# A change to a kernel

A Trainium2 kernel in raw Bass. Each change is traced through the code before it is run; then its result is given, and at the end why.

## The inputs

From the reference program:

~~~python
D_MODEL = 1024
BATCH = 1
SEQ = 256
DEPTH = 1
GRID_W = 64
CTX_LEN = 256
BLK = 128
WINDOW = 128
ROPE_BASE = 10000.0
EPS = 1e-6
NEG = -1e30
A_HEADS = 8
A_KV = 2
A_DH = 64
B_GROUPS = 4
B_DG = 64
B_CHUNK = 128
C_HEADS = 4
C_DQ = 32
C_DV = 64
D_MIX = A_HEADS * A_DH + B_GROUPS * B_DG + C_HEADS * C_DV
OFF_AQ = 0
OFF_AK = OFF_AQ + A_HEADS * A_DH
OFF_AV = OFF_AK + A_KV * A_DH
OFF_BU = OFF_AV + A_KV * A_DH
OFF_BV = OFF_BU + B_GROUPS * B_DG
OFF_CQ = OFF_BV + B_GROUPS * B_DG
OFF_CK = OFF_CQ + C_HEADS * 2 * C_DQ
OFF_CV = OFF_CK + C_HEADS * 2 * C_DQ
D_IN = OFF_CV + C_HEADS * C_DV
MOE_GROUPS = 4
MOE_PER_GROUP = 4
N_EXPERTS = MOE_GROUPS * MOE_PER_GROUP
MOE_TOPK = 2
D_EXPERT = 512
DEPTH_2 = 2
HEAD_DIM = 64
ROPE_DIM = HEAD_DIM // 4
ROPE_THETA = 500000.0
Q_BLOCK = 128
NEG_INF = -1e30
RMS_EPS = 1e-6
NSA_HEADS = 4
NSA_CMP_LEN = 32
NSA_CMP_STRIDE = 16
NSA_CMP_HIDDEN = 128
NSA_SEL_LEN = 64
NSA_SEL_TOPK = 16
NSA_WINDOW = 512
NSA_FORCE_SCORE = 1e4
FOX_HEADS = 6
def setup_inputs(seed=0):
    out = dict(first_inputs(seed))
    for name, value in second_inputs(seed + 1).items():
        if name != "x":
            out[name + "_2"] = value
    return out
def setup_inputs(seed=0):
    import zlib
    import numpy as np
    out = dict(_drawn_inputs(seed))
    spreads = {}
    factors = {'b_ada': 6.269,
     'g_mix': 8.0,
     'sink': 8.0,
     'bs_tok': 8.0,
     'g_tok': 8.0,
     'lam_q1': 64.0,
     'lam_k1': 8.0,
     'lam_q2': 8.0,
     'lam_k2': 8.0,
     'g_sub': 64.0,
     'g_ffn': 8.0,
     'b_rg': 8.0,
     'b_re': 27.483,
     'g_final': 106.017,
     'norm_g_2': 10.852,
     'nsa_cmp_pe_2': 64.0,
     'ada_b_2': 5.283,
     'nsa_cmp_w1_2': 3.788,
     'nsa_cmp_w2_2': 3.224,
     'fox_f_bias_2': 3.517}
    for name, (base, spread) in spreads.items():
        noise = np.random.default_rng([zlib.crc32(name.encode()), seed]).standard_normal(out[name].shape)
        drawn = base * np.exp(spread * noise) if base else spread * noise
        out[name] = jnp.asarray(drawn.astype(out[name].dtype))
    for name, factor in factors.items():
        out[name] = (out[name] * factor).astype(out[name].dtype)
    return out
~~~

## The kernel

This version passes the check below. Parts that the changes do not touch are left out, as marked.

~~~python
from contextlib import ExitStack
import numpy as np
import concourse.bass as bass
from concourse import mybir
F32 = mybir.dt.float32
F32R = mybir.dt.float32r
BF16 = mybir.dt.bfloat16
ACT = mybir.ActivationFunctionType
ALU = mybir.AluOpType
AX = mybir.AxisListType
P = 128
S = 256
# ... lines 13 to 21 left out
B_G, B_D = 4, 64
C_H, C_Q, C_V = 4, 32, 64
OFF_AQ, OFF_AK, OFF_AV, OFF_BU, OFF_BV, OFF_CQ, OFF_CK, OFF_CV, D_IN = 0, 512, 640, 768, 1024, 1280, 1536, 1792, 2048
# ... lines 25 to 30 left out
LAYERS = 2
# ... lines 32 to 60 left out
    at, n = {}, 0
    for name, width in fields:
        at[name] = slice(n, n + width)
        n += width
    return at, n
S1, S1_W = columns([("c", 8), ("cc", 8), ("c2", 8), ("gmix", 8), ("gffn", 8), ("bada", 48 + 72 * LAYERS), ("wr", 160), ("br", 20),
                    ("sink", 8), ("lam", 128), ("gtok", 256), ("gsub", 64), ("ws", 512), ("bs", 4)])
# ... lines 68 to 73 left out
        self.up = (sem, 1)
    def at(self, k=0, layer=0):
        return self.sem, layer * self.per + (k + 1)
def bass_network(nc, W, AD, x_in, ctx_in, s1_in, s2_in, k1_in, masks_in, gf_in, out):
    with ExitStack() as ctx:
# ... lines 79 to 95 left out
        s1 = sb("s1", [P, S1_W])
# ... lines 97 to 115 left out
        PS = ctx.enter_context(nc.psum_tensor("PS", [P, 8, 512], F32))
# ... lines 117 to 129 left out
        pj = z(0, 4096).rearrange("p (t n) -> p t n", t=2)
# ... lines 131 to 207 left out
        def half_sum(pe, v, bank, e=0):
            vv = v - PE_HALVES
            pe.wait_ge(ada_used, e * 4 + (2 * vv + 2))
            if vv >= 2:
                pe.wait_ge(ada_out.sem, e * 2 + (vv - 1))
            for c in range(4):
                ins = nc.tensor.matmul(PS[:, bank, c:c + 1], acc[:, v % 2, c * P:(c + 1) * P], ones[:, 0:1],
                                       start=True, stop=True)
            ins.then_inc(*ada_sum.up)
        def half_out(dve, v, bank, e=0):
            dve.wait_ge(ada_sum.sem, e * 2 + (v - PE_HALVES + 1))
            b0 = S1["bada"].start
            if isinstance(e, int):
                dst = mod1[:, 4 * v:4 * v + 4] if v < B1_HALVES else mod2[:, 4 * (v - B1_HALVES):4 * (v - B1_HALVES) + 4]
                bias = s1[:, b0 + 4 * v:b0 + 4 * v + 4]
            else:
                dst = mod2[:, bass.ds(e * 8 + 4 * (v - B1_HALVES), 4)]
                bias = s1[:, bass.ds(e * 8 + (b0 + 4 * v), 4)]
            nc.vector.tensor_tensor(dst, PS[:, bank, 0:4], bias, ALU.add).then_inc(*ada_out.up)
# ... lines 227 to 410 left out
        def hidden_pe(pe, n, c0, E0, h0, moe, row_at, lo_at=None):
# ... lines 412 to 418 left out
            def body(g, e):
# ... lines 420 to 422 left out
                if moe:
                    pe.wait_ge(h_made, h0 + e * 2 + g)
                    half_sum(pe, EARLY_HALVES - 2 + g, 2 * (1 - g % 2), e)
# ... lines 426 to 428 left out
            if moe:
                half_sum(pe, N_HALVES - 1, 0)
# ... lines 431 to 445 left out
        def hidden_dve(dve, n, c0, E0, h0, moe):
            def body(g, e):
# ... lines 448 to 453 left out
                dve_lo(dve, g, h0, e)
                if moe:
                    half_out(dve, v - 1, 2 * (1 - g % 2), e)
                    half_steps(dve, v, 1, e)
                conv_lo(dve, c + 2 + RING, E0 + e * 2)
            conv_lo(dve, c0 + RING, E0)
            dve_h(dve, 0, h0, moe)
            conv_lo(dve, c0 + 1 + RING, E0)
            dve_lo(dve, 0, h0)
            hidden_loop(dve, n, body)
            if moe:
                half_out(dve, N_HALVES - 1, 0)
        N1, N3 = Norm("n1", 3), Norm("n3", 2, stats_only=True)
        proj_mm, proj_out, rope_a, rope_c, t1_mm, t1_out = (
            sig(n) for n in ("proj_mm", "proj_out", "rope_a", "rope_c", "t1_mm", "t1_out"))
        s_mm, negmax, exp_done, p_turned, pt_out, pv_done, o_out = (
            sig(f"b1_{n}") for n in ("scores", "negmax", "exp", "p_turned", "pt_out", "pv", "o_out"))
        sink_sum, sink_exp, lam_sum, lam_exp, gelu_done, var_done, vn_scale, vn_done, gm_mm, yb_done, yc_var, yc_scale = (
            sig(n) for n in ("sink_sum", "sink_exp", "lam_sum", "lam_exp", "gelu_done", "var_done", "vn_scale", "vn_done",
                             "gm_mm", "yb_done", "yc_var", "yc_scale"))
        y1_turned, y1_hi, y1_lo, y1_half = sig("y1_turned"), sig("y1_hi"), sig("y1_lo"), sig("y1_half")
        def out_product(pe, c, e, half_done):
            for w in range(4):
                u = unit(pe, c + w, e)
                for tiles in ((0, 1),) if w < 3 else ((0,), (1,)):
                    for kk in range(2):
                        ins = rows_product(u, kk, hhi[:, 2 * w + kk], hlo[:, 2 * w + kk], 4, w + kk == 0, w + kk == 4, False, tiles)
                    if tiles == (0,):
                        ins.then_inc(*half_done.up)
                ins.then_inc(unit_used, 1)
        router_hi, router_lo, logits, route_d, route_a, gates_done, gt_mm, gt_out, gb_mm, gb_out = (
            sig(n) for n in ("router_hi", "router_lo", "logits", "route_d", "route_a", "gates_done", "gt_mm", "gt_out",
                             "gb_mm", "gb_out"))
        cond_done = sig("cond_done")
        xc_tok = z(0, 2048).rearrange("p (t n) -> p t n", t=2)
        crow = z(2048, 2048)
        xcn = z(4096, 2048).rearrange("p (t n) -> p t n", t=2)
        zhi, zlo = zr[:, 0], zr[:, 1]
        nm1, nms, den1, rd1 = sm[:, 0:32], sm[:, 32:48], sm[:, 48:80], sm[:, 80:112]
        lsum, lexp, lam, nsink, stmp, vstat, gsub8 = (sm[:, 112:114], sm[:, 114:116], sm[:, 116:117], sm[:, 120:128],
                                                      sm[:, 128:144], sm[:, 144:168], sm[:, 192:256])
        IN_UNITS = [(OFF_AK, 0), (OFF_AQ, None), (OFF_AQ + 256, None), (OFF_BU, None), (OFF_BV, None), (OFF_CQ, None),
                    (OFF_CK, 256), (OFF_CV, 512)]
        EARLY_UNITS = 6
        CTX_UNITS = [u_ for u_, (_, c_) in enumerate(IN_UNITS) if c_ is not None]
        FILL = {}
        for u_, (_, c_) in enumerate(IN_UNITS):
            for src_ in (("c", "x") if c_ is not None else ("x",)):
                FILL[u_, src_] = len(FILL)
        TURNS = [(pc[:, :, 0:P], ak[:, 0:256], 1.0), (pj[:, :, OFF_AK:OFF_AK + P], ak[:, 256:512], 1.0)]
        TURNS += [(pj[:, :, P * b:P * b + P], aq[:, b], A_D ** -0.5) for b in range(4)]
        for b_ in range(2):
            TURNS += [(pc[:, :, 256 + P * b_:256 + P * b_ + P], ck[:, b_, 0:256], 1.0),
                      (pj[:, :, OFF_CK + P * b_:OFF_CK + P * b_ + P], ck[:, b_, 256:512], 1.0),
                      (pj[:, :, OFF_CQ + P * b_:OFF_CQ + P * b_ + P], cq[:, b_], C_Q ** -0.5)]
        PASSES = 32
        def bc(ap, shape):
            return ap.unsqueeze(len(shape) - 1).to_broadcast(shape)
        def mid(ap, shape):
            return ap.unsqueeze(1).to_broadcast(shape)
        def rope(eng, ops, x, cos, sin, tmp):
            x1, x2 = x
            t1, t2, t3, t4 = tmp
            ops.tensor_tensor(t1, x1, cos, ALU.mult)
            ops.tensor_tensor(t2, x2, sin, ALU.mult)
            ops.tensor_tensor(t3, x1, sin, ALU.mult)
            ops.tensor_tensor(t4, x2, cos, ALU.mult)
            eng.drain()
            ops.tensor_tensor(x1, t1, t2, ALU.subtract)
            return ops.tensor_tensor(x2, t3, t4, ALU.add)
        def a_scores(p):
            t, j = (p % 16) // 8, p % 8
            if p < 16:
                r = slice(64 * (j % 2), 64 * (j % 2) + 64)
                kv = j % 2
                v = [pc[:, c, P + 64 * kv:P + 64 * kv + 64] for c in range(2)]
                v += [pj[:, c, OFF_AV + 64 * kv:OFF_AV + 64 * kv + 64] for c in range(2)]
                return aq[r, j // 2, t * P:(t + 1) * P], ak[r, :], v
            r, h = slice(32 * (j % 4), 32 * (j % 4) + 32), j // 2
            v = [pc[:, c, 512 + 64 * h:512 + 64 * h + 64] for c in range(2)]
# ... lines 534 to 543 stand in the diff
        def gates_pe(pe):
            pe.wait_ge(*gates_done.at(0))
            for t in range(NT):
                ins = nc.tensor.transpose(PS[0:NE, 3, t * P:(t + 1) * P], sm[:, 40 + NE * t:40 + NE * t + NE], ident)
            ins.then_inc(*gt_mm.up)
            pe.wait_ge(*gt_out.at(0))
            for i in range(NE // 2):
                if i >= 2:
                    pe.wait_ge(*gb_out.at(i - 2))
                for j in range(2):
                    e = 2 * i + j
                    ins = nc.tensor.matmul(PS[:, 2 + i % 2, j * 256:(j + 1) * 256], ident[0:NE, e:e + 1].to_broadcast([NE, P]),
                                           gateT[0:NE, :], start=True, stop=True)
                ins.then_inc(*gb_mm.up)
            pe.wait_ge(*gb_out.at(NE // 2 - 1))
        def gates_act(act):
            act.wait_ge(*gt_mm.at(0))
            nc.scalar.activation(gateT[0:NE, :], PS[0:NE, 3, 0:256], ACT.Copy).then_inc(*gt_out.up)
            for i in range(NE // 2):
                act.wait_ge(*gb_mm.at(i))
                nc.scalar.activation(gb[:, 512 * i:512 * i + 512], PS[:, 2 + i % 2], ACT.Copy).then_inc(*gb_out.up)
        def route_dve(dve):
            code4 = s_code
            L4, E16 = L[:, :, 0:4], L[:, :, 4:20]
            a = [sm[:, 80 + 8 * i:88 + 8 * i].rearrange("p (t n) -> p t n", t=2) for i in range(12)]
            m = [sm[:, 176 + 2 * i:178 + 2 * i] for i in range(12)]
            prod = sm[:, 208:240].rearrange("p (t g j) -> p t g j", t=2, g=MG)
            s4 = [P, 2, 4]
            def best(x, top, mask, eq, cm):
                nc.vector.tensor_reduce(top, x, AX.X, ALU.max)
                dve.drain()
                nc.vector.tensor_tensor(eq, x, bc(top, s4), ALU.is_ge)
                dve.drain()
                nc.vector.tensor_tensor(eq, eq, mid(code4, s4), ALU.mult)
                dve.drain()
                nc.vector.tensor_reduce(cm, eq, AX.X, ALU.max)
                dve.drain()
                nc.vector.tensor_tensor(mask, eq, bc(cm, s4), ALU.is_equal)
                dve.drain()
            dve.wait_ge(*logits.at(0))
            nc.vector.tensor_tensor(L, PS[:, 6, 0:64].rearrange("p (t n) -> p t n", t=2)[:, :, 0:20],
                                    mid(s1[:, S1["br"]], [P, 2, 20]), ALU.add)
            dve.drain()
            best(L4, m[0], a[0], a[1], m[1])
            nc.vector.tensor_tensor(a[2], L4, bc(m[0], s4), ALU.subtract).then_inc(*route_d.up)
            nc.vector.tensor_tensor(prod, E16.rearrange("p t (g j) -> p t g j", g=MG), bc(a[0], [P, 2, 4, 4]), ALU.mult)
            dve.drain()
            nc.vector.tensor_reduce(a[4], prod.rearrange("p t g j -> p t j g"), AX.X, ALU.add)
            dve.drain()
            best(a[4], m[2], a[5], a[6], m[3])
            nc.vector.scalar_tensor_tensor(a[7], a[5], NEG, a[4], ALU.mult, ALU.add)
            dve.drain()
            best(a[7], m[4], a[8], a[9], m[5])
            nc.vector.tensor_tensor(m[6], m[4], m[2], ALU.subtract).then_inc(*route_d.up)
            dve.wait_ge(*route_a.at(1))
            nc.vector.tensor_reduce(m[8], a[3], AX.X, ALU.add)
            nc.vector.tensor_scalar(m[9], m[7], 1.0, None, ALU.add)
            dve.drain()
            nc.vector.tensor_tensor(m[10], m[8], m[9], ALU.mult)
            dve.drain()
            nc.vector.reciprocal(m[8], m[10])
            dve.drain()
            nc.vector.tensor_tensor(m[9], m[8], m[7], ALU.mult)
            dve.drain()
            nc.vector.tensor_tensor(a[5], a[5], bc(m[8], s4), ALU.mult)
            nc.vector.tensor_tensor(a[8], a[8], bc(m[9], s4), ALU.mult)
            dve.drain()
            nc.vector.tensor_tensor(a[5], a[5], a[8], ALU.add)
            dve.drain()
            for t in range(NT):
                ins = nc.vector.tensor_tensor(gates[:, t], bc(a[0][:, t], [P, 4, 4]), mid(a[5][:, t], [P, 4, 4]), ALU.mult)
            ins.then_inc(*gates_done.up)
        def route_act(act):
            for i, (src, dst) in enumerate(((96, 104), (188, 190))):
                n = 8 if i == 0 else 2
                act.wait_ge(*route_d.at(i))
                nc.scalar.activation(sm[:, dst:dst + n], sm[:, src:src + n], ACT.Exp).then_inc(*route_a.up)
        s_code = k1[:, K1["code"]][:, 0:4]
        def pe_block1(pe):
            pe.wait_ge(small_in, 32)
            pe.wait_ge(*cond_done.at(0))
            for v in range(PE_HALVES):
                if v >= 2:
                    pe.wait_ge(*ada_rows_out.at(v - 2))
                for i in range(2):
                    pe.wait_ge(ada_landed[i], 16 * (v + 1))
                    for k in range(4):
                        n = 4 * i + k
                        ins = nc.tensor.matmul(PS[0:2, 6 + v % 2, :], cs[:, n:16:8], ada[:, i, 512 * k:512 * k + 512],
                                               start=n == 0, stop=n == 7)
                    ins.then_inc(ada_used_pe, 1)
            norm_pe(pe, N1, 0, 0, xn, range(4))
            pe.wait_ge(*ada_rows_out.at(PE_HALVES - 1))
            for c in range(16):
                ins = nc.tensor.transpose(PS[:, 6, 2 * c:2 * c + 2], crow[0:2, c * P:(c + 1) * P], ident[0:2, 0:2])
            ins.then_inc(*ada_cols.up)
            pe.wait_ge(*mod_ready.at(0))
            norm_pe(pe, N1, 1, 0, xcn, range(4, 8))
            pe.wait_ge(*N1.lo.at(7))
            for u in range(EARLY_UNITS):
                both = unit(pe, u)
                for src in ("c", "x"):
                    if (u, src) not in FILL:
                        continue
                    f = FILL[u, src]
                    if f >= 6:
                        pe.wait_ge(*proj_out.at(f - 6))
                    xh, xl = (hhi, hlo) if src == "x" else (zhi, zlo)
# ... lines 652 to 658 stand in the diff
                    ins = nc.tensor.transpose(PS[:, bank, t * P:(t + 1) * P], src[:, t], ident)
                ins.then_inc(*t1_mm.up)
            pe.wait_ge(*proj_out.at(FILL[EARLY_UNITS - 1, "x"]))
            for i in range(6):
                if i == 1:
                    pe.wait_ge(*rope_a.at(0))
                if i >= 4:
                    pe.wait_ge(*t1_out.at(i - 4))
# ... lines 667 to 678 stand in the diff
                if i < PASSES:
                    q, k, _ = a_scores(i)
                    if i >= 2:
                        pe.wait_ge(*exp_done.at(i - 2))
                    if i == 16:
                        pe.wait_ge(*t1_out.at(len(TURNS) - 1))
                    if i < 16:
                        nc.tensor.matmul(PS[:, i % 2], idb[:, :], masks[:, i // 8], start=True, stop=False)
                    nc.tensor.matmul(PS[:, i % 2], q, k, start=i >= 16, stop=True).then_inc(*s_mm.up)
                if 1 <= i <= PASSES:
                    p = i - 1
                    pe.wait_ge(*exp_done.at(p))
                    if p >= 2:
                        pe.wait_ge(*pt_out.at(p - 2))
                    for c in range(4):
                        ins = nc.tensor.transpose(PS[:, 2 + p % 2, c * P:(c + 1) * P], pr[:, p % 2, c * P:(c + 1) * P], ident)
                    ins.then_inc(*p_turned.up)
                if i >= 2:
                    p = i - 2
                    pe.wait_ge(*pt_out.at(p))
                    if p == 8:
                        pe.wait_ge(*yb_done.at(0))
                    if p % 8 == 0 and p >= 16:
                        pe.wait_ge(*o_out.at(p // 8 - 2))
                    v = a_scores(p)[2]
                    for c in range(4):
                        ins = nc.tensor.matmul(PS[:, 4 + (p // 8) % 2, 64 * (p % 8):64 * (p % 8) + 64],
# ... lines 706 to 712 stand in the diff
                    u, src, tile = D_TURNS[i]
                    if tile == 0 and i:
                        pe.wait_ge(*proj_out.at(FILL[u, src] - 1))
                    xh, xl = (hhi, hlo) if src == "x" else (zhi, zlo)
# ... lines 717 to 722 stand in the diff
                        pe.wait_ge(*rope_c.at(0))
                    else:
                        pe.wait_ge(*t1_out.at(i - C_TURN0 + 5))
                    turn_pair(i - C_TURN0 + 6, 7)
            pe.wait_ge(*o_out.at(3))
            turn(pe, y1_turned, xn, 0, DC)
            gate_pe(pe, N1, 0, 0, 4)
            pe.wait_ge(*N1.row.at(0))
            pe.wait_ge(*ada_out.at(EARLY_HALVES - 2 - PE_HALVES))
            pe.wait_ge(*y1_lo.at(3))
            out_product(pe, 8, 0, y1_half)
            norm_pe(pe, N1, 2, 0, xn, NB)
            gate_pe(pe, N1, 1, 0, 2)
            pe.wait_ge(*N1.lo.at(11))
            pe.wait_ge(*router_lo.at(0))
            for t in range(NT):
                for k in range(DC):
                    ts = slice(t * P, (t + 1) * P)
                    ins = mm3(PS[:, 6, 32 * t:32 * t + 20], hhi[:, k, ts], hlo[:, k, ts], rh[:, k], rl[:, k], k == 0, k == DC - 1)
            ins.then_inc(*logits.up)
            hidden_pe(pe, MOE_GROUPS, B1_UNITS, 0, 0, True, N1.row.at(1))
        def act_block1(act):
            act.wait_ge(small_in, 32)
            nc.scalar.activation(cs[:, :], s1[:, 0:24], ACT.Silu).then_inc(*cond_done.up)
            w0 = S1["wr"].start
            nc.scalar.activation(rh[:, :, :], s1[:, w0:w0 + 160].rearrange("p (k n) -> p k n", k=8),
                                 ACT.Copy).then_inc(*router_hi.up)
            act.wait_ge(x_landed, 32)
            norm_act(act, N1, 0, 0, xs, xn)
            norm_act_ctx(act)
            for v in range(PE_HALVES):
                act.wait_ge(ada_used_pe, 2 * v + 2)
                nc.scalar.activation(crow[0:2, 512 * v:512 * v + 512], PS[0:2, 6 + v % 2, :], ACT.Copy).then_inc(*ada_rows_out.up)
            spread_act(act, N1, 0, 0, hhi, mod1[:, 0:8], range(4), am)
            spread_act(act, N1, 1, 0, zhi, modc[:, 0:8], range(4, 8), am2)
            for u in range(RING):
                conv_hi(act, u)
            for u in range(EARLY_UNITS):
                for src in ("c", "x"):
                    if (u, src) in FILL:
                        if src == "c":
                            act.wait_ge(*proj_mm.at(CTX_UNITS.index(u)))
                            dst = pc[:, :, IN_UNITS[u][1]:IN_UNITS[u][1] + 256]
                        else:
                            act.wait_ge(unit_used, u + 1)
                            dst = pj[:, :, IN_UNITS[u][0]:IN_UNITS[u][0] + 256]
                        nc.scalar.activation(dst, PS[:, FILL[u, src] % 6].rearrange("p (t n) -> p t n", t=2),
                                             ACT.Copy).then_inc(*proj_out.up)
                conv_hi(act, u + RING)
                if u == 4:
                    act.drain()
                    uv = pj[:, :, OFF_BU:OFF_CQ]
                    nc.scalar.activation(uv, uv, ACT.Gelu_apprx_tanh).then_inc(*gelu_done.up)
            def turned_out(i, bank):
                _, dst, scale = TURNS[i]
                act.wait_ge(*t1_mm.at(i))
                nc.scalar.activation(dst, PS[:, bank, 0:256], ACT.Copy, scale=scale).then_inc(*t1_out.up)
            for i in range(6):
                turned_out(i, i % 4)
            act.wait_ge(*lam_sum.at(0))
            nc.scalar.activation(lexp, lsum, ACT.Exp).then_inc(*lam_exp.up)
            for i in range(PASSES + 1):
                if i < PASSES:
                    act.wait_ge(*negmax.at(i))
                    if i >= 2:
                        act.wait_ge(*p_turned.at(i - 2))
                    bias = nms[:, i:i + 1] if i < 16 else nm1[:, i:i + 1]
                    nc.scalar.activation(pr[:, i % 2], PS[:, i % 2], ACT.Exp, bias=bias,
                                         accum_out=den1[:, i:i + 1]).then_inc(*exp_done.up)
                if i >= 1:
                    p = i - 1
                    act.wait_ge(*p_turned.at(p))
                    if p >= 2:
                        act.wait_ge(*pv_done.at(p - 2))
                    nc.scalar.activation(pt[:, p % 2], PS[:, 2 + p % 2], ACT.Copy).then_inc(*pt_out.up)
                if D_TURNS.get(i - 1, (0, 0, 0))[2]:
                    u, src, _ = D_TURNS[i - 1]
                    o = IN_UNITS[u]
                    act.wait_ge(*(proj_mm.at(CTX_UNITS.index(u)) if src == "c" else (unit_used, u + 1)))
                    dst = pc[:, :, o[1]:o[1] + 256] if src == "c" else pj[:, :, o[0]:o[0] + 256]
# ... lines 803 to 805 left out
                if C_TURN0 < i <= C_TURN0 + 6:
                    turned_out(i - 1 - C_TURN0 + 6, 7)
# ... lines 808 to 830 left out
        def pool_block1(pool):
# ... lines 832 to 841 left out
            for t in range(NT):
                x = pj[:, t, 0:640].rearrange("p (h f s n) -> p h f s n", h=10, f=2, s=2)
# ... lines 844 to 852 left out
            for t in range(NT):
                x = pj[:, t, OFF_CQ:OFF_CV].rearrange("p (h f s n) -> p h f s n", h=16, f=2, s=2)
# ... lines 855 to 866 left out
            def gate_hidden(g, e):
                pool.wait_ge(silu_done, e * 2 + (g + 1))
                if g:
                    pool.wait_ge(h_made, e * 2 + g)
                a = (g // 2) * 256
                w = gb[:, a:a + 256] if isinstance(e, int) else gb[:, bass.ds(e * 256 + a, 256)]
                nc.gpsimd.tensor_tensor(hg, hs, mid(w, [P, 2, 256]), ALU.mult).then_inc(gated, 1)
            pool.wait_ge(*gb_out.at(NE // 2 - 1))
            gate_hidden(0, 0)
            hidden_loop(pool, MOE_GROUPS, gate_hidden)
            norm_pool(pool, N3, 0, 0)
        def dve_block1(dve):
            dve.wait_ge(*router_hi.at(0))
            w0 = S1["wr"].start
            nc.vector.tensor_tensor(rl[:, :, :], s1[:, w0:w0 + 160].rearrange("p (k n) -> p k n", k=8),
                                    rh[:, :, :].bitcast(F32), ALU.subtract).then_inc(*router_lo.up)
            lm = s1[:, S1["lam"]].rearrange("p (a b n) -> p a b n", a=2, b=2)
            lt = sm[:, 0:64].rearrange("p (a n) -> p a n", a=2)
            nc.vector.tensor_tensor(lt, lm[:, :, 0], lm[:, :, 1], ALU.mult)
            nc.vector.tensor_scalar(nsink, s1[:, S1["sink"]], -1.0, None, ALU.mult)
            nc.vector.tensor_scalar(gsub8, s1[:, S1["gsub"]], 1.0 - LAM_INIT, None, ALU.mult)
            dve.drain()
            nc.vector.tensor_reduce(lsum, lt, AX.X, ALU.add).then_inc(*lam_sum.up)
            norm_dve(dve, N1, 0, 0, xs, xn)
            norm_dve(dve, N1, 1, 0, xc_tok, xcn)
            dve.wait_ge(*ada_cols.at(0))
            cols = PS[:, 6, 0:32].rearrange("p (c s) -> p s c", s=2)
            b0 = S1["bada"].start
            nc.vector.tensor_tensor(mod1[:, 0:16], cols[:, 0], s1[:, b0:b0 + 16], ALU.add)
            nc.vector.tensor_tensor(modc[:, :], cols[:, 1], s1[:, b0:b0 + 16], ALU.add).then_inc(*mod_ready.up)
            dve.drain()
            factors_dve(dve, N1, mod1[:, 8:16], s1[:, S1["gmix"]], am)
            factors_dve(dve, N1, modc[:, 8:16], s1[:, S1["gmix"]], am2)
            spread_dve(dve, N1, 0, 0, hhi, hlo, mod1[:, 0:8], range(4), am)
            spread_dve(dve, N1, 1, 0, zhi, zlo, modc[:, 0:8], range(4, 8), am2)
            for u in range(RING):
                conv_lo(dve, u)
            def normalise_v():
                dve.wait_ge(*gelu_done.at(0))
                for t in range(NT):
                    v4 = pj[:, t, OFF_BV:OFF_CQ].rearrange("p (g n) -> p g n", g=4)
                    nc.vector.tensor_reduce(vstat[:, 16 + 4 * t:20 + 4 * t], v4, AX.X, ALU.add)
                dve.drain()
                nc.vector.tensor_scalar(vstat[:, 16:24], vstat[:, 16:24], -1.0 / B_D, None, ALU.mult)
                dve.drain()
                sq = xn[:, :, 0:256]
                for t in range(NT):
                    v4 = pj[:, t, OFF_BV:OFF_CQ].rearrange("p (g n) -> p g n", g=4)
                    nc.vector.tensor_tensor(v4, v4, bc(vstat[:, 16 + 4 * t:20 + 4 * t], [P, 4, 64]), ALU.add)
                dve.drain()
                nc.vector.tensor_tensor(sq, pj[:, :, OFF_BV:OFF_CQ], pj[:, :, OFF_BV:OFF_CQ], ALU.mult)
                dve.drain()
                for t in range(NT):
                    nc.vector.tensor_reduce(vstat[:, 4 * t:4 * t + 4], sq[:, t].rearrange("p (g n) -> p g n", g=4), AX.X, ALU.add)
                dve.drain()
                nc.vector.tensor_scalar(vstat[:, 0:8], vstat[:, 0:8], 1.0 / B_D, EPS, ALU.mult, ALU.add).then_inc(*var_done.up)
            def scale_v():
                dve.wait_ge(*vn_scale.at(0))
                for t in range(NT):
                    v4 = pj[:, t, OFF_BV:OFF_CQ].rearrange("p (g n) -> p g n", g=4)
                    nc.vector.tensor_tensor(v4, v4, bc(vstat[:, 8 + 4 * t:12 + 4 * t], [P, 4, 64]), ALU.mult)
                dve.drain()
                nc.vector.tensor_tensor(pj[:, :, OFF_BV:OFF_CQ], pj[:, :, OFF_BV:OFF_CQ], mid(s1[:, S1["gtok"]], [P, 2, 256]),
                                        ALU.mult).then_inc(*vn_done.up)
            def gated_out():
                dve.wait_ge(*gm_mm.at(0))
                for g in range(B_G):
                    b = S1["bs"].start + g
                    ins = nc.vector.scalar_tensor_tensor(
                        xn[:, :, 512 + 64 * g:576 + 64 * g], PS[:, 5, g * P:(g + 1) * P].rearrange("p (t n) -> p t n", t=2),
                        s1[:, b:b + 1], pj[:, :, OFF_BU + 64 * g:OFF_BU + 64 * g + 64], ALU.add, ALU.mult)
                ins.then_inc(*yb_done.up)
            for u in range(EARLY_UNITS):
                conv_lo(dve, u + RING)
                if u >= 3:
                    half_out(dve, u + 1, 6 + (u + 1) % 2)
                if u == 5:
                    normalise_v()
                half_steps(dve, u + 4, 0)
                if u == 5:
# ... lines 947 to 953 stand in the diff
            nc.vector.tensor_scalar(lam, lam, -LAM_INIT, None, ALU.add)
            dve.drain()
            def finish(f):
                t = f % 2
                O = PS[:, 4 + f % 2].rearrange("p (j n) -> p j n", j=8)
                dn, rd = den1[:, 8 * f:8 * f + 8], rd1[:, 8 * f:8 * f + 8]
                if f < 2:
                    dve.wait_ge(*sink_exp.at(f))
                    nc.vector.tensor_tensor(dn, dn, stmp[:, 8 * f:8 * f + 8], ALU.add)
                    dve.drain()
                dve.wait_ge(*pv_done.at(8 * f + 7))
                nc.vector.reciprocal(rd, dn)
                dve.drain()
                if f < 2:
                    nc.vector.tensor_tensor(xn[:, t, 0:512].rearrange("p (j n) -> p j n", j=8), O, bc(rd, [P, 8, 64]),
                                            ALU.mult).then_inc(*o_out.up)
                    return
                second = rd.rearrange("p (h m) -> p m h", m=2)[:, 1]
                nc.vector.tensor_scalar(second, second, lam, None, ALU.mult)
                dve.drain()
                both = row[:, 0:512].rearrange("p (j n) -> p j n", j=8)
                bh = row[:, 0:512].rearrange("p (h m n) -> p m h n", h=4, m=2)
                o4 = row[:, 512:768].rearrange("p (h n) -> p h n", h=4)
                q4 = row[:, 768:1024].rearrange("p (h n) -> p h n", h=4)
                nc.vector.tensor_tensor(both, O, bc(rd, [P, 8, 64]), ALU.mult)
                dve.drain()
                nc.vector.tensor_tensor(o4, bh[:, 0], bh[:, 1], ALU.add)
                dve.drain()
                nc.vector.tensor_tensor(q4, o4, o4, ALU.mult)
                dve.drain()
                nc.vector.tensor_reduce(vstat[:, 0:4], q4, AX.X, ALU.add)
                dve.drain()
                nc.vector.tensor_scalar(vstat[:, 0:4], vstat[:, 0:4], 1.0 / C_V, EPS, ALU.mult, ALU.add).then_inc(*yc_var.up)
                dve.wait_ge(*yc_scale.at(t))
                nc.vector.tensor_tensor(o4, o4, bc(vstat[:, 4:8], [P, 4, 64]), ALU.mult)
                dve.drain()
                nc.vector.tensor_tensor(xn[:, t, 768:1024].rearrange("p (h n) -> p h n", h=4), o4, mid(gsub8, [P, 4, 64]),
                                        ALU.mult).then_inc(*o_out.up)
            for i in range(PASSES + 3):
                if i < PASSES:
                    dve.wait_ge(*s_mm.at(i))
                    ins = nc.vector.tensor_reduce(nm1[:, i:i + 1], PS[:, i % 2], AX.X, ALU.max, negate=True)
                    if i < 16:
                        dve.drain()
                        ins = nc.vector.tensor_tensor(nms[:, i:i + 1], nm1[:, i:i + 1], nsink[:, i % 8:i % 8 + 1], ALU.min)
                    ins.then_inc(*negmax.up)
                if i in (7, 15):
                    dve.drain()
                    t = i // 8
                    nc.vector.tensor_tensor(stmp[:, 8 * t:8 * t + 8], s1[:, S1["sink"]], nms[:, 8 * t:8 * t + 8],
                                            ALU.add).then_inc(*sink_sum.up)
                if i % 8 == 2 and i >= 8:
                    finish(i // 8 - 1)
                done = D_TURNS.get(i - 1, (0, 0, 0))
                if done[1] == "x" and done[2]:
                    conv_lo(dve, done[0] + RING)
                for m in (2 * i, 2 * i + 1):
                    v, n = ATT_V0 + m // 8, m % 8
                    if v < EARLY_HALVES:
                        if n == 6:
# ... lines 1014 to 1019 stand in the diff
            split_dve(dve, y1_hi, y1_lo, 0, 4, 0)
            for u in range(8, 11):
                conv_lo(dve, u + RING)
            factors_dve(dve, N1, mod1[:, 32:40], s1[:, S1["gffn"]], am)
            dve.wait_ge(*N1.row.at(0))
            gate_dve(dve, N1, mod1[:, 40:48], 1.0)
            residual(dve, N1.x_new, (y1_half.at(0), (unit_used, B1_UNITS)))
            norm_dve(dve, N1, 2, 0, xs, xn)
            spread_dve(dve, N1, 2, 0, hhi, hlo, mod1[:, 24:32], NB, am)
            conv_lo(dve, 11 + RING)
            route_dve(dve)
            hidden_dve(dve, MOE_GROUPS, B1_UNITS, 0, 0, True)
            residual(dve, N1.x_new, ((y_sum, 1), (y_sum, 2)))
            conv_lo(dve, B1_UNITS + 3 * MOE_GROUPS - 1 + RING, 0)
            final_norm(dve, 0, xs, N2.x_new)
        def final_norm(dve, k, dst, done):
            dve.wait_ge(gf_landed, 16 * (k + 1))
            for t in range(NT):
                dve.wait_ge(*N3.rstd.at(2 * k + t))
                nc.vector.scalar_tensor_tensor(dst[:, t], xs[:, t], st[:, 4 + t:5 + t], gfin, ALU.mult,
                                               ALU.mult).then_inc(*done.up)
        N2 = Norm("n2", 3)
        names = {"q_out": 12, "rope2": 1, "fox_abs": 1, "fox_ln": 1, "fox_log": 1, "cum_mm": 1, "cum_out": 1, "cum_turned": 1,
                 "fox_rows": 1, "tb_mm": 17, "tb_act": 9, "tb_dve": 8, "cb_made": 1, "cb_hi": 1, "cb_lo": 1,
                 "hid_made": 1, "ck_mm": 1, "ck_out": 1, "cs_mm": 1, "cs_sub": 1, "zeroed": 1, "hid_turned": 1, "hid_act": 1, "oc_out": 1, "sig_done": 3, "y_half": 1, "cs_exp": 1, "cs_done": 1, "cp_mm": 1,
                 "cp_out": 1, "oc_mm": 1, "s2_mm": 20, "negmax2": 20, "exp2": 20, "p2_turned": 20, "pt2_out": 20, "pv2": 20,
                 "ya_done": 1, "den_ln": 1, "lse_sub": 1, "lse_exp": 1, "m_out": 12, "y2_turned": 7, "y2_hi": 7,
                 "y2_lo": 7, "dil_mm": 1, "br_out": 3, "y2_made": 1}
        B = {n: sig(n, per) for n, per in names.items()}
        PASSES2 = 20
        FILL_BANK = (4, 5, 6, 4, 5)
        ORDER2 = list(range(11, 17)) + list(range(11))
        nm2, den2, rd2, fz, fe, lf, ge, fac = (sm[:, 0:40], sm[:, 40:80], sm[:, 80:120], sm[:, 120:132], sm[:, 132:144],
                                               sm[:, 144:156], sm[:, 156:180], sm[:, 180:256])
        ac = acc[:, :, :].rearrange("p a n -> p (a n)")
        ct, e16, hidc, kcs, vcs, m8, s8, r8, lnd, lmx, lsm = (
            ac[:, 512:768].rearrange("p (t n) -> p t n", t=2), ac[:, 128:256], ac[:, 256:288], ac[:, 320:336],
            ac[0:16, 336:400], ac[:, 400:408], ac[:, 408:416], ac[:, 416:424], ac[:, 424:436], ac[:, 436:440], ac[:, 440:444])
        w8 = [ac[:, 448 + 8 * i:456 + 8 * i] for i in range(3)]
        lw = ac[:, 480:492]
        cb = a2[:, 1024:2048]
        cb_hi, cb_lo = (zr[:, i, 0:4].rearrange("p c n -> p (c n)") for i in range(2))
        hidt = ac[:, 768:896]
        pc2 = qj[0:16, :, C_FQ:C_FQ + 512]
        oc_part = ac[:, 512:1024]
        tbf = tb.rearrange("p b n -> p (b n)")
        nsa_part = [tbf[:, 6 * S:8 * S], tbf[:, 8 * S:10 * S]]
        dil_part = [tbf[:, b * S:b * S + S] for b in (2, 3, 4)]
        G = [qj[:, :, 256 * f:256 * f + 256] for f in range(5)] + [qj[:, :, C_FQ + 256 * f:C_FQ + 256 * f + 256] for f in range(3)]
        G += [s1[:, 512 * f:512 * f + 512].rearrange("p (t n) -> p t n", t=2) for f in range(2)]
        G += [xn[:, :, 768:1024], oc_part.rearrange("p (t n) -> p t n", t=2)]
        ATT_GATES = {3 * (h // 2) + h % 2: (5 + h // 2, h % 2) for h in range(14)}
        FF0, QK0 = LAYER0, LAYER0 + FFN_UNITS
        CM0 = QK0 + 15
        BR0 = QK0 + 26
        CG = [QK0 + 12 + f + (2 if f >= 3 else 0) for f in range(12)]
        WO0, FF1 = BR0 + 3, QK0 + MIX_UNITS
        def pass2(p):
            if p < 8:
                h = p % 4
                r = slice(64 * (h % 2), 64 * (h % 2) + 64)
                k = (T_SW if h % 2 == 0 else T_WS) if p < 4 else (T_WS if h % 2 == 0 else T_SW)
                return tb[r, T_NQ + h // 2], tb[r, k], 0, C_VS if p < 4 else C_VW
            h = p - 8 if p < 14 else p - 14
            r = slice(64 * (h % 2), 64 * (h % 2) + 64)
            if p < 14:
                return tb[r, T_DQ + h // 2], tb[r, T_DK + h // 2], 1 + h // 2, C_DV + 64 * h
            return tb[r, T_FQ + h // 2], tb[r, T_FK + h // 2], 0, C_FV + 64 * h
        def y_slot(first, n):
            return xn[:, :, first:first + 64 * n].rearrange("p t (h n) -> p h t n", h=n)
        def pe_norm2(pe, k, l):
            norm_pe(pe, N2, k, l, xn, NB)
            gate_pe(pe, N2, k, l, 2)
        def lo_at(k, l):
            return [N2.lo.at(4 * k + b, l) for b in range(4)]
        def pe_layer(pe, l):
            E0 = l * (LAYER_UNITS // RING)
            pe_norm2(pe, 0, l)
            hidden_pe(pe, FFN_GROUPS, FF0, E0, l * (2 * FFN_GROUPS) + MOE_GROUPS, False, N2.row.at(0, l), lo_at(0, l))
            pe_norm2(pe, 1, l)
# ... lines 1100 to 1545 left out
        def _(sp):
            sp.dma_start(s1[:, :], s1_in).then_inc(small_in, 16)
# ... lines 1548 to 1652 left out
def kernel(**inputs):
# ... lines 1654 to 1659 left out
    starts = [OFF_AK, None, None, OFF_BU, OFF_BV, OFF_CQ, OFF_CK, OFF_CV]
# ... lines 1661 to 1666 left out
    gate, up, down = [], [], []
# ... lines 1668 to 1695 left out
    s1 = np.zeros((P, S1_W), np.float32)
    put = lambda name, v: s1.__setitem__((slice(None), S1[name]), v)
# ... lines 1698 to 1710 left out
    put("ws", a["ws_tok"][0].transpose(2, 0, 1).reshape(P, 512))
# ... lines 1712 to 1720 left out
    arrays = {"stream": stream, "ada": ada, "x": a["x"][0], "ctx": a["ctx"][0], "small1": s1, "small2": s2, "consts": k1,
# ... lines 1722 to 1729 left out
~~~

## The check

Each version is built for the chip and then run in the instruction-level simulator with its race detector on. The run must end, and the outputs must be finite and agree with the reference within bounds. A version can fail by a data race, a semaphore race, a deadlock, NaN or inf, wrong values, a read of memory that it has not written, or a refusal by the build. The simulator fills memory that was never written with NaN and refuses most reads of bytes that still belong to an earlier tile.

## Change 1, to the kernel above

~~~diff
--- before.py
+++ after.py
@@ -534,10 +534,11 @@
             v += [pj[:, c, OFF_CV + 64 * h:OFF_CV + 64 * h + 64] for c in range(2)]
             return cq[r, j // 4, t * P:(t + 1) * P], ck[r, j // 4, :], v
         ATT_V0 = EARLY_UNITS + PE_HALVES
-        ATT_SUMS = {1: ATT_V0 - 1}
+        ATT_SUMS = {0: ATT_V0 - 2, 3: ATT_V0 - 1}
         ATT_SUMS.update({4 * k + 5: ATT_V0 + k for k in range(EARLY_HALVES - 1 - ATT_V0)})
-        D_TURNS = {4 * u_ + 2 * x_ + t_: (6 + u_, "cx"[x_], t_) for u_ in range(2) for x_ in range(2) for t_ in range(2)}
-        C_TURN0 = len(D_TURNS)
+        D_TURNS = dict(zip((0, 1, 2, 3, 5, 6, 8, 9), ((6 + u_, x_, t_) for u_ in range(2) for x_ in "cx" for t_ in range(2))))
+        C_TURN0 = max(D_TURNS) + 1
+        GM_TURN = 4
         L = sm[:, 0:40].rearrange("p (t n) -> p t n", t=2)
         gates = sm[:, 40:72].rearrange("p (t g j) -> p t g j", t=2, g=MG)
         gateT = z(8704, 256)
@@ -652,7 +653,6 @@
                     project(both, xh, xl, f % 6).then_inc(unit_used if src == "x" else proj_mm.sem, 1)
                 if u >= 2:
                     half_sum(pe, u + 2, 6 + u % 2)
-            half_sum(pe, 8, 6)
             def turn_pair(i, bank):
                 src = TURNS[i][0]
                 for t in range(NT):
@@ -667,12 +667,6 @@
                 turn_pair(i, i % 4)
             pe.wait_ge(*t1_out.at(5))
             pe.wait_ge(*ada_out.at(7 - PE_HALVES))
-            pe.wait_ge(*vn_done.at(0))
-            w0 = S1["ws"].start
-            for g in range(B_G):
-                ins = nc.tensor.matmul(PS[:, 5, g * P:(g + 1) * P], s1[:, w0 + g * P:w0 + (g + 1) * P],
-                                       pj[:, :, OFF_BV + 64 * g:OFF_BV + 64 * g + 64], start=True, stop=True)
-            ins.then_inc(*gm_mm.up)
             pe.wait_ge(*const_made.at(0))
             pe.wait_ge(mask_in, 16)
             for i in range(PASSES + 2):
@@ -706,7 +700,7 @@
                                                pt[:, p % 2, c * P:(c + 1) * P], v[c], start=c == 0, stop=c == 3)
                     ins.then_inc(*pv_done.up)
                 if i in ATT_SUMS:
-                    if i == 1:
+                    if i == 3:
                         pe.wait_ge(*ada_out.at(8 - PE_HALVES))
                     half_sum(pe, ATT_SUMS[i], 6)
                 if i in D_TURNS:
@@ -717,6 +711,13 @@
                     ins = project(unit(pe, u), xh, xl, 7, (tile,))
                     if tile:
                         ins.then_inc(unit_used if src == "x" else proj_mm.sem, 1)
+                if i == GM_TURN:
+                    pe.wait_ge(*vn_done.at(0))
+                    w0 = S1["ws"].start
+                    for g in range(B_G):
+                        ins = nc.tensor.matmul(PS[:, 5, g * P:(g + 1) * P], s1[:, w0 + g * P:w0 + (g + 1) * P],
+                                               pj[:, :, OFF_BV + 64 * g:OFF_BV + 64 * g + 64], start=True, stop=True)
+                    ins.then_inc(*gm_mm.up)
                 if C_TURN0 <= i < C_TURN0 + 6:
                     if i == C_TURN0:
                         pe.wait_ge(*proj_out.at(len(FILL) - 1))
@@ -947,7 +948,6 @@
                     scale_v()
                 half_steps(dve, u + 4, 1)
             half_out(dve, 7, 7)
-            half_out(dve, 8, 6)
             dve.wait_ge(*lam_exp.at(0))
             nc.vector.tensor_tensor(lam, lexp[:, 1:2], lexp[:, 0:1], ALU.subtract)
             dve.drain()
@@ -1014,6 +1014,8 @@
                             half_out(dve, v - 1, 6)
                         half_step(dve, v, n)
                 if i == 2:
+                    half_out(dve, 8, 6)
+                if i == GM_TURN + 2:
                     gated_out()
             dve.drain()
             gate_dve(dve, N1, mod1[:, 16:24], 1.0)
~~~

### Trace

1. Hunks in order.
 - Tables: `ATT_SUMS` gains {0: v8, 3: v9}; `D_TURNS` moves to keys 0,1,2,3,5,6,8,9; `C_TURN0` becomes `max(D_TURNS) + 1`; `GM_TURN = 4` is new.
 - PE: `half_sum(pe, 8, 6)` leaves the lead-in (bank 6, `acc[:, 0]`, `ada_sum`).
 - PE: the `gm_mm` block with its `vn_done` wait leaves the lead-in (bank 5).
 - PE: the `ada_out.at(8 - PE_HALVES)` wait moves to i == 3.
 - PE: the `gm_mm` block returns at i == 4.
 - DVE: `half_out(dve, 8, 6)` leaves the lead-in and returns at i == 2; `gated_out()` moves from i == 2 to i == 6.

2. Constants. `crow` has 2048 columns at 512 per half, so `PE_HALVES` is 4 and `ATT_V0` = 6 + 4 = 10. `ATT_SUMS` is therefore {0: 8, 3: 9, 5: 10, 9: 11, ...}. `FILL` is numbered (0,c)=0, (0,x)=1, units 1 to 5 = 2 to 6, (6,c)=7, (6,x)=8, (7,c)=9, (7,x)=10. `TURNS` has 2 + 4 + 2·3 = 12 entries. The keys of `D_TURNS` end at 9, so `C_TURN0` = 10, where it was 8.

3. Half 8 on PE. At i = 0 `half_sum(8)` waits `ada_used` ≥ 2·4+2 = 10 and `ada_out` ≥ 3. The DVE lead-in supplies halves 4, 5, 6 at u = 3, 4, 5, and half 7 after that. The PE also waits `ada_out.at(3)`, that is ≥ 4, before the loop. Bank 6 was last read for half 6, so it is free. This closes.

4. Half 8 on DVE. Could `half_step(dve, 10, 0)` at DVE i = 0 overwrite `acc[:, 0]` while the PE still reads it for half 8, now that `half_out(8)` comes only at i = 2? The body of `half_step` is left out. The lead-in has the same need: at u = 2, `half_steps(dve, 6, 0)` reuses the buffer of half 4 with no `half_out` before it, so some ordering sits in unseen lines, or in the steps function only. The printed lines do not decide it; it stays a possible race.

5. Half 9. The PE at i = 3 waits `ada_out` ≥ 5. DVE gives the fifth at i = 2, after `s_mm` of pass 2, which the PE issued at its own i = 2. `half_out(9)` at DVE i = 3 (m = 6, n = 6) waits `ada_sum` ≥ 6, which the PE supplies at i = 3. Before that sum the PE needs `exp_done` of passes 1 and 2 and `pt_out` of passes 0 and 1; DVE's reductions for these are earlier in its stream. No cycle here.

6. The `gm_mm` block. Removed with it from the lead-in is the `vn_done` wait. `ada_out.at(3)` still follows `scale_v` in DVE's program, and the wait itself moves along with its matmuls. Bank 5 belongs to fill 5 earlier, whose exit is covered by the wait for `proj_out` of fill 6. PV uses bank 4 for p = 0 to 7 and bank 5 from p = 8, at PE i = 10, behind `yb_done`. `gated_out` at DVE i = 6 waits `gm_mm` from PE i = 4. The PE at i = 10 then waits for DVE i = 6, whose needs (`s_mm` of pass 6, `gm_mm`) are earlier on the PE. This closes. Its output, `xn` columns 512 to 767, does not meet what `finish` writes at columns 0 to 511.

7. `D_TURNS` on PE and ACT. Entries are 0,1 → (6,c); 2,3 → (6,x); 5,6 → (7,c); 8,9 → (7,x). ACT drains bank 7 where `D_TURNS.get(i - 1)[2]` is 1, at i = 2, 4, 7, 10. The PE at i = 2 waits for fill 7, which ACT does at its i = 2 after exp 2 and `pt` of pass 1; both sources precede the wait inside PE i = 2. The PE at i = 5 waits for fill 8, from ACT i = 4. The PE at i = 8 waits for fill 9, from ACT i = 7. All close.

8. Start of the C turns. The PE at i = 10 waits `proj_out` of fill 10 and `rope_c`. ACT does fill 10 at its i = 10, behind exp 10 (scores 10 were issued at the top of PE i = 10) and `pt` of pass 9 (transposed in the same PE trip). `pv_done` of pass 7 came at PE i = 9. No cycle here on the printed lines; the pool lines for `rope_c` are left out.

9. End of the C turns. The range is `C_TURN0 <= i < C_TURN0 + 6`, so the PE runs `turn_pair` for TURNS 6 to 11 at i = 10 to 15. ACT runs `turned_out(i - 1 - C_TURN0 + 6, 7)` for `C_TURN0 < i <= C_TURN0 + 6`: i = 11 gives entry 6, i = 16 gives entry 11. Formerly entry 11 left ACT at i = 14. Does anything need entry 11 before ACT reaches the end of trip 16?

10. The PE at i = 16 executes `if i == 16: pe.wait_ge(*t1_out.at(len(TURNS) - 1))`, a wait for `t1_out` ≥ 12, before the matmul that increments `s_mm` for pass 16. DVE at i = 16 begins with `dve.wait_ge(*s_mm.at(i))`, value 17, and only then increments `negmax`. ACT at i = 16 begins with `act.wait_ge(*negmax.at(i))`, and reaches `turned_out(11, 7)`, which makes the twelfth `t1_out`, only at the bottom of that trip.

11. Can another increment break the circle? `t1_out` is incremented once per `turned_out`: six in the lead-in, then one each at ACT i = 11 to 15, total 11. `negmax` has one increment per DVE pass, and 16 exist (passes 0 to 15). `s_mm` stands at 16. The PE has no other source of scores. The Trainium skill says that the ScalarE and VectorE queues are strict FIFO and that matmuls start and complete in program order, so ACT cannot pass its own wait to reach entry 11. The three engines wait in a ring: PE on ACT, ACT on DVE, DVE on PE.

12. Weighing. The ring in steps 9 to 11 holds on every schedule and uses only printed lines. The `acc[:, 0]` question of step 4 depends on an unseen body and is only possible. No new operand or space demand suggests a refusal by the build. The forecast is a hang at pass 16, with `t1_out` stuck at 11 of 12.

Verdict before the run: it deadlocks (chance of passing: 3 in 100).

### Result

The version deadlocked.

~~~text
DeadlockException: Deadlock detected!
simulate(): machine quiescent with 15 timeline(s) still parked — deadlock:
  Core 0: ACT waits for DVE, DVE waits for PE, PE waits for ACT.
  The program has branches, so an instruction said to be still to come may never run.
  Core 0: ACT is stuck at I-5261 (EventSemaphore, just before kernel.py:791): b1_negmax (Sem153) is 16 and must be >= 17. DVE I-6725 (TensorReduce, kernel.py:995) would add 1, but DVE is stuck at it; 15 more instructions would add to it.
  Core 0: DVE is stuck at I-6725 (TensorReduce, kernel.py:995): b1_scores (Sem152) is 16 and must be >= 17. PE I-1268 (Matmult, kernel.py:681) would add 1, but PE is stuck at it; 15 more instructions would add to it.
  Core 0: PE is stu
~~~

## Trying a fix

Steps 9 to 11 found this: `b1_negmax` and `b1_scores`, both 16 of 17, are ACT's and DVE's lines; PE's is cut off. Key 9 sets `C_TURN0` to 10. `TURNS` entry 11 must leave ACT by trip 15; dropping the gap at 7 does that, sparing `GM_TURN`.

~~~diff
--- before.py
+++ after.py
@@ -537,5 +537,5 @@
         ATT_SUMS = {0: ATT_V0 - 2, 3: ATT_V0 - 1}
         ATT_SUMS.update({4 * k + 5: ATT_V0 + k for k in range(EARLY_HALVES - 1 - ATT_V0)})
-        D_TURNS = dict(zip((0, 1, 2, 3, 5, 6, 8, 9), ((6 + u_, x_, t_) for u_ in range(2) for x_ in "cx" for t_ in range(2))))
+        D_TURNS = dict(zip((0, 1, 2, 3, 5, 6, 7, 8), ((6 + u_, x_, t_) for u_ in range(2) for x_ in "cx" for t_ in range(2))))
         C_TURN0 = max(D_TURNS) + 1
         GM_TURN = 4
~~~

`C_TURN0` becomes 9, so PE turns entries 6 to 11 at i = 9 to 14 and ACT supplies the twelfth `t1_out` in trip 15, before PE's wait at 16. PE at i = 7 now needs fill 9 from ACT trip 7, whose transpose precedes that wait. All counts stay. The remaining risk is step 4: whether the unseen `half_step` orders reuse of `acc[:, 0]` after half 8's sum; it likely does, as the lead-in needs it too. Chance of passing: 86 in 100.

The patched version passed the check.

The pass confirms that entry 11 from ACT trip 15 meets the wait of PE trip 16, and that the kept move of half 8 raises no race in the simulator; no chip ran it. It cures the fault. What it gives up is the free trip 7 between unit 7's c and x turns. `GM_TURN` stays. No other printed line needs mending, but `C_TURN0` has no guard: a highest key of 9 would stall again.

## Why change 1 failed

The rule comes from the code's waits and increments: a wait that gates the next pass's scores needs its last increment from an instruction that does not itself depend on those scores, so in ACT's order it must stand before the wait for their `negmax`. In the kernel before the change `C_TURN0` was 8, so ACT made entry 11 at i = 14, two trips ahead of the wait. The same waits would stall a chip: the Trainium skill's page on debugging hangs lists an unsatisfiable set of semaphore waits as a usual cause.

The trace in hindsight. Steps 9 to 11 hold and decided the case. The 15 further instructions that the message names match passes 17 to 31.

Step 4 rested on the left-out body of `half_step`. The failing run reported no race there before it stopped. The patched version keeps the same placement of half 8 and passed the check, so the doubt is settled for the simulator only. Step 8 left `rope_c` to unprinted pool lines; the stall lies after that wait, at i = 16, so PE got past it.

To carry over. When a change shifts the start of a software-pipelined stage, recompute the consumer engine's last trip, here `C_TURN0 + 6`, and compare it with every fixed-trip wait on that stage, here `i == 16`. Where the increment sits at the bottom of a trip whose top depends on what the wait gates, the last increment must come at least one trip before the trip of the wait.
